# A change to a kernel

A Trainium2 kernel in raw Bass. Each change is traced through the code before it is run; then its result is given, and at the end why.

## The inputs

From the reference program:

~~~python
D_MODEL = 1024
BATCH = 1
SEQ = 256
DEPTH = 1
CHUNK = 64
HEAD_DIM = 64
N_RWKV_HEADS = 8
N_FOX_HEADS = 8
D_RWKV = N_RWKV_HEADS * HEAD_DIM
D_FOX = N_FOX_HEADS * HEAD_DIM
D_MIX = D_RWKV + D_FOX
DECAY_LORA = 64
AAA_LORA = 64
GATE_LORA = 128
R_OFF = 0
K_OFF = D_RWKV
V_OFF = 2 * D_RWKV
WD_OFF = 3 * D_RWKV
AD_OFF = WD_OFF + DECAY_LORA
GD_OFF = AD_OFF + AAA_LORA
RWKV_COLS = GD_OFF + GATE_LORA
FOX_COLS = 4 * D_FOX + N_FOX_HEADS
D_IN = RWKV_COLS + FOX_COLS
Q_BLOCK = 128
N_EXPERTS = 32
TOP_K = 4
D_EXPERT = D_MODEL
SWIGLU_ALPHA = 1.702
SWIGLU_LIMIT = 7.0
EXPERT_BLOCK = 256
NORM_EPS = 1e-6
GN_EPS = 64e-5
N_MOD = 6
kernel_name = 'hybrid_rwkv7_fox_moe_adaln_block'
_drawn_inputs = setup_inputs
def setup_inputs(seed: int = 0):
    key = jax.random.key(seed)
    ks = jax.random.split(key, 32)
    f32 = jnp.float32
    L = DEPTH
    nrm = lambda k, shape, s: jax.random.normal(k, shape, f32) * s
    gain = lambda k, shape: 1.0 + 0.05 * jax.random.normal(k, shape, f32)
    return {
        'x': nrm(ks[0], (BATCH, SEQ, D_MODEL), 1.0),
        'c': nrm(ks[1], (BATCH, D_MODEL), 1.0),
        'w_ada': nrm(ks[2], (L, D_MODEL, N_MOD * D_MODEL), D_MODEL ** -0.5),
        'b_ada': nrm(ks[3], (L, N_MOD * D_MODEL), 0.02),
        'norm1_g': gain(ks[4], (L, D_MODEL)),
        'w_in': nrm(ks[5], (L, D_MODEL, D_IN), D_MODEL ** -0.5),
        'mu_shift': jax.random.uniform(ks[6], (L, RWKV_COLS), f32),
        'w0': jax.random.uniform(ks[7], (L, D_RWKV), f32, -6.0, -1.0),
        'w2': nrm(ks[8], (L, DECAY_LORA, D_RWKV), 0.5 * DECAY_LORA ** -0.5),
        'a0': nrm(ks[9], (L, D_RWKV), 0.5),
        'a2': nrm(ks[10], (L, AAA_LORA, D_RWKV), AAA_LORA ** -0.5),
        'g2': nrm(ks[11], (L, GATE_LORA, D_RWKV), GATE_LORA ** -0.5),
        'k_k': 0.85 + nrm(ks[12], (L, D_RWKV), 0.05),
        'k_a': gain(ks[13], (L, D_RWKV)),
        'r_k': nrm(ks[14], (L, N_RWKV_HEADS, HEAD_DIM), 0.1),
        'gn_w': gain(ks[15], (L, D_RWKV)),
        'gn_b': nrm(ks[16], (L, D_RWKV), 0.02),
        'b_f': jax.random.uniform(ks[17], (L, N_FOX_HEADS), f32, 1.0, 5.0),
        'q_norm_g': gain(ks[18], (L, HEAD_DIM)),
        'k_norm_g': gain(ks[19], (L, HEAD_DIM)),
        'o_norm_g': gain(ks[20], (L, HEAD_DIM)),
        'w_out': nrm(ks[21], (L, D_MIX, D_MODEL), D_MIX ** -0.5),
        'norm2_g': gain(ks[22], (L, D_MODEL)),
        'w_router': nrm(ks[23], (L, D_MODEL, N_EXPERTS), D_MODEL ** -0.5),
        'b_router': nrm(ks[24], (L, N_EXPERTS), 0.01),
        'w_gate_up': nrm(ks[25], (L, N_EXPERTS, D_MODEL, 2 * D_EXPERT), D_MODEL ** -0.5),
        'b_gate_up': nrm(ks[26], (L, N_EXPERTS, 2 * D_EXPERT), 0.02),
        'w_down': nrm(ks[27], (L, N_EXPERTS, D_EXPERT, D_MODEL), D_EXPERT ** -0.5),
        'b_down': nrm(ks[28], (L, N_EXPERTS, D_MODEL), 0.02),
        'final_g': gain(ks[29], (D_MODEL,)),
    }
def setup_inputs(seed=0):
    import zlib
    import numpy as np
    out = dict(_drawn_inputs(seed))
    spreads = {}
    factors = {'gn_w': 2.972,
     'gn_b': 4.077,
     'q_norm_g': 4.365,
     'k_norm_g': 4.3,
     'b_router': 3.106,
     'b_gate_up': 6.822,
     'b_down': 8.0}
    for name, (base, spread) in spreads.items():
        noise = np.random.default_rng([zlib.crc32(name.encode()), seed]).standard_normal(out[name].shape)
        drawn = base * np.exp(spread * noise) if base else spread * noise
        out[name] = jnp.asarray(drawn.astype(out[name].dtype))
    for name, factor in factors.items():
        out[name] = (out[name] * factor).astype(out[name].dtype)
    return out
~~~

## The kernel

This version passes the check below. Parts that the changes do not touch are left out, as marked.

~~~python
import concourse.bass as bass
from concourse import mybir
from contextlib import ExitStack
F32 = mybir.dt.float32
F32R = mybir.dt.float32r
I32 = mybir.dt.int32
I8 = mybir.dt.int8
U32 = mybir.dt.uint32
ALU = mybir.AluOpType
ACT = mybir.ActivationFunctionType
AX = mybir.AxisListType
P = 128
D = 1024
KT = D // P
T = 256
TT = T // P
# ... lines 17 to 19 left out
NC = 512
# ... lines 21 to 23 left out
NE = 32
TOPK = 4
CT = 4
# ... lines 27 to 32 left out
NADA = 6 * D // NC
NROWS = NADA - 4
# ... lines 35 to 57 left out
def build(nc, x, c, w_ada, b_ada, norm1_g, w_in, mu_shift, w0, w2, a0, a2, g2, k_k, k_a, r_k, gn_w,
          gn_b, b_f, q_norm_g, k_norm_g, o_norm_g, w_out, norm2_g, w_router, b_router, w_gate_up,
          b_gate_up, w_down, b_down, final_g, out, dbg=None):
    ctx = ExitStack()
    with ctx:
        sems = {}
        def S(name):
            if name not in sems:
                sems[name] = ctx.enter_context(nc.semaphore(name))
            return sems[name]
# ... lines 68 to 79 left out
        both = Region((nc.sbuf_base + 63) // 64 * 64)
        raw = both("raw", [P, RING, KT, NC])
        ident = both("ident", [P, P])
# ... lines 83 to 89 left out
        shT = both("shT", [P, 2, CT])
# ... lines 91 to 93 left out
        xT = moe("xT", [P, 2, CT, CAP])
# ... lines 95 to 97 left out
        gatehot = moe("gatehot", [P, TT, CT, CAP])
# ... lines 99 to 103 left out
        evg = place("evg", [P, NC], F32, base + 16 * SLOT + SLOT // 2)[0]
# ... lines 105 to 109 left out
        dn2 = [place(f"dn2_{u}", [P, 2 * D], F32, base + n * SLOT)[0] for u, n in enumerate((19, 21, 25))]
        def at_slot(n, name, shape, dt=F32, off=0):
            return place(name, shape, dt, base + n * SLOT + off)[0]
# ... lines 113 to 116 left out
        x_sb = at_slot(4, "x_sb", [P, TT, D])
# ... lines 118 to 127 left out
        loraa = at_slot(16, "loraa", [P, 2, T], off=2048)
# ... lines 129 to 131 left out
        pr = at_slot(17, "pr", [P, 2, 3 * P])
        nBb = at_slot(17, "nBb", [P, NF, P], off=2048)
        e_b = at_slot(18, "e_b", [P, NF, T])
# ... lines 135 to 140 stand in the diff
        g_f = at_slot(19, "g_f", [P, NF, T])
        lora_w = at_slot(20, "lora_w", [P, NC])
        g2_sb = at_slot(20, "g2_sb", [P, NC], off=2048)
        bonus = at_slot(20, "bonus", [P, NF, T])
        first4 = at_slot(21, "first4", [P, NC])
        kinv = at_slot(21, "kinv", [P, T])
        R0 = at_slot(21, "R0", [P, NF, P])
        nBbt = at_slot(21, "nBbt", [P, NC], off=2048)
# ... lines 149 to 151 left out
        Kb = at_slot(24, "Kb", [P, NF, P], off=2048)
        prT = at_slot(24, "prT", [P, 2, 3 * P])
        Vt = at_slot(4, "Vt", [P, TT, NC])
        MV0 = at_slot(5, "MV0", [P, NC])
        MVA = at_slot(10, "MVA", [P, NH, 2, HD])
        Kbt = at_slot(5, "Kbt", [P, NC], off=2048)
# ... lines 158 to 164 left out
        oinv = at_slot(11, "oinv", [P, T], off=2048)
        yinv = at_slot(11, "yinv", [P, T], off=3072)
        ring_at = (nc.sbuf_base + 63) // 64 * 64
        LR = place("LR", [P, NU, 4, P], F32, ring_at + 4 * KT * NC * 4)[0]
        t_at = ring_at + SRING * KT * NC * 4
# ... lines 170 to 186 left out
        csw = tail("csw", [P, KT, CAP + NROWS - 1])
        sumsel = tail("sumsel", [P, NROWS])
        rowv = at_slot(16, "rowv", [NROW, P])
        xsq = at_slot(8, "xsq", [P, TT, D])
# ... lines 191 to 199 left out
        mid4 = tail("mid4", [P, NC])
        TMA = at_slot(0, "TMA", [P, NH, 2, HD])
        TMV0 = at_slot(2, "TMV0", [P, NC], off=2048)
# ... lines 203 to 207 left out
        x1 = at_slot(4, "x1", [P, TT, D])
        gate1 = at_slot(6, "gate1", [P, D])
        shrow = at_slot(9, "shrow", [KT, P])
        scale2 = at_slot(8, "scale2", [P, D])
# ... lines 212 to 218 stand in the diff
        brt = rt("brt", [P, NE])
        logits = rt("logits", [P, TT, NE])
# ... lines 221 to 238 left out
        biasT = at_slot(16, "biasT", [P, NE, 4, 4])
        xtmp = at_slot(23, "xtmp", [P, TT, NC])
        isum = rt("isum", [P, 1])
# ... lines 242 to 247 left out
        x1q = at_slot(16, "x1q", [P, D])
        gate2 = at_slot(8, "gate2", [P, D])
        yo = at_slot(4, "yo", [P, TT, D])
        yq = at_slot(6, "yq", [P, D])
        ss3 = at_slot(7, "ss3", [P, 4])
        rs3 = at_slot(7, "rs3", [P, 2], off=64)
        mod_d = nc.dram_tensor("mod_rows", [4 * D], F32, kind="Internal").ap()
        cum_d = nc.dram_tensor("cum_rows", [NH * T], F32, kind="Internal").ap()
        bank = [ctx.enter_context(nc.psum_tensor(f"bank{i}", [P, NC], F32)) for i in range(8)]
# ... lines 257 to 264 left out
        where = {u: n for n, u in enumerate(stream)}
# ... lines 266 to 269 left out
        place_of = {m: n for n, m in enumerate(ORDER)}
        def used(n):
# ... lines 272 to 274 left out
            return {'ada': (S("ada_used"), j + 1), 'out': (S("wo_mm"), 3 + j)}[kind]
# ... lines 276 to 281 left out
        def gu_src(e, u):
            return gu_view[bass.ds(e, 1), :, u:u + 1, :].rearrange("e p k n -> (e p) (k n)")
        def dn_src(e, u):
# ... lines 285 to 291 stand in the diff
        def dn_slab(u, p):
            return dn2[u][:, :] if p and u < 3 else ring_half(8 + u)
        def dn_in(u, p):
            return S(f"dn_loaded{u}_{p}" if u < 3 else "dn_loaded3")
        def load_gu(sp, e, u, p):
            sp.dma_start(gu_slab(u, p), gu_src(e, u)).then_inc(S(f"gu_loaded{u}_{p}"), 16)
        def load_dn(sp, e, u, p):
            sp.dma_start(dn_slab(u, p), dn_src(e, u)).then_inc(dn_in(u, p), 16)
        last = raw[:, RING_ORDER[0], :, :].rearrange("p k n -> p (k n)")
        fg = last[:, 3 * D:4 * D]
        def pairs(b, at=0):
            first = at + b // 2 * 2 * P + b % 2
            return slice(first, first + 2 * P - 1, 2)
        def halves(half):
            return slice(half * HD, half * HD + HD), slice((1 - half) * HD, (1 - half) * HD + HD)
        def tile_of(h):
            return h // 2, slice(HD * (h % 2), HD * (h % 2) + HD)
# ... lines 309 to 312 left out
        def _(sp):
            sp.dma_start(x_sb[:, :, :], x[0].rearrange("(t p) n -> p t n", p=P)).then_inc(S("x_in"), 16)
            for n, (kind, j) in enumerate(stream):
                if n >= SRING:
                    sp.wait_ge(*used(n - SRING))
                if n == 2:
                    sp.wait_ge(S("rows_in"), 16 * NROWDMA)
                src = {'ada': w_ada, 'in': w_in, 'out': w_out}[kind][0]
                w = min(NC, src.shape[1] - j * NC)
                sp.dma_start(raw[:, slot_of(n), :, 0:w], wview(src)[:, :, j * NC:j * NC + w])\
                  .then_inc(S(f"w_loaded{n % SRING}"), 16)
            ring_free = {1: used(NS - 3), 3: (S("tx_mm"), 3), 4: (S("y_mm"), 3), 5: (S("y_mm"), 3)}
            for cc in range(KT):
                sp.wait_ge(*ring_free[RING_ORDER[cc // 2]])
                load_gu(sp, 0, cc, 0)
# ... lines 328 to 343 stand in the diff
                for u in range(KT):
                    sp.wait_ge(*gu_done(before, u))
                    load_gu(sp, e + 1, u, p)
            def next_dn(e, before, p):
                for u in range(3):
                    sp.wait_ge(*dn_done(before, u))
                    load_dn(sp, e, u, p)
            before = sp.value_load(last_item[0:1, 0:1], min_val=0, max_val=NI)
            next_gu(1, before, 0)
            with sp.Fori(1, NE // 2 - 1) as q:
                for p in range(2):
                    e = 2 * q + p
                    before = sp.value_load(last_item[0:1, bass.ds(e - 2, 1)], min_val=0, max_val=NI)
                    next_dn(e, before, p)
                    before = sp.value_load(last_item[0:1, bass.ds(e - 1, 1)], min_val=0, max_val=NI)
                    next_gu(e, before, 1 - p)
            before = sp.value_load(last_item[0:1, NE - 4:NE - 3], min_val=0, max_val=NI)
            next_dn(NE - 2, before, 0)
            before = sp.value_load(last_item[0:1, NE - 3:NE - 2], min_val=0, max_val=NI)
            next_gu(NE - 2, before, 1)
            next_dn(NE - 1, before, 1)
            before = sp.value_load(last_item[0:1, NE - 2:NE - 1], min_val=0, max_val=NI)
            sp.wait_ge(*gu_done(before, 1))
            sp.dma_start(fg, final_g.partition_broadcast(P)).then_inc(S("end_in"), 16)
            for n in range(2 * TT):
                t, cols = n // 2, slice(n % 2 * NC, (n % 2 + 1) * NC)
                sp.wait_ge(S("out_ready"), n + 1)
                sp.dma_start(out[0, t * P:(t + 1) * P, cols], yo[:, t, cols]).then_inc(S("out_done"), 16)
            sp.wait_ge(S("out_done"), 16 * 2 * TT)
        @block.gpsimd
        def _(pool):
# ... lines 375 to 383 left out
            step(g.memset(ident[:, :], 0.0))
            keep(ident[:, :], [[-1, P]], 0, 1, ALU.not_equal, 1.0)
# ... lines 386 to 395 left out
            for half in range(2):
                rows = slice(half * HD, half * HD + HD)
                step(g.tensor_copy(hsum[:, half:half + 1], blk[:, half * HD:half * HD + 1]))
                step(g.tensor_copy(identd[rows, :], ident[rows, rows]))
            step(g.memset(hsum[:, 2:CAP], 0.0))
            step(g.tensor_scalar(center[:, :], blk[:, :], -1.0 / HD, None, ALU.mult))
            g.tensor_tensor(center[:, :], center[:, :], ident[:, :], ALU.add).then_inc(S("consts"), 1)
            step(g.memset(lev[:, :, :], 0))
            step(g.memset(levT[:, :, :], 0))
            for n, m in enumerate(LEVELS):
# ... lines 406 to 411 left out
            for half in range(2):
                rows = slice(half * HD, half * HD + HD)
# ... lines 414 to 425 left out
            for part in range(4):
                hs = slice(2 * part, 2 * part + 2)
                mask = causal[:, :].unsqueeze(1).to_broadcast([P, 2, P])
                step(g.tensor_tensor(cumm[:, hs, :], cumb[:, hs, 0:P], mask, ALU.add))
                g.tensor_tensor(cumb[:, hs, P:T], cumb[:, hs, P:T], mask, ALU.add).then_inc(S("tiles_ready"), 1)
                pool.wait_ge(S("tiles_ready"), part + 1)
            pool.wait_ge(S("p_mm"), INT)
            g.memset(TF[HD:P, :, 0:HD], 0.0).then_inc(S("tiles_ready"), 1)
            pool.wait_ge(S("tiles_ready"), 5)
# ... lines 435 to 438 left out
            pool.dma_start(wr[:, :, :], wview(w_router[0])).then_inc(S("late2_in"), 16)
            pool.wait_ge(S("mod_out"), 16)
            for n, t in enumerate((gate1, scale2)):
                row = (0, 2)[n]
                pool.dma_start(t[:, :], mod_d[row * D:(row + 1) * D].partition_broadcast(P))\
                    .then_inc(S("late_in"), 16)
            for q in range(CT):
                pool.dma_start(bdn[q * NE:(q + 1) * NE, :], b_down[0]).then_inc(S("late2_in"), 16)
            pool.dma_start(brt[:, :], b_router[0].partition_broadcast(P)).then_inc(S("late2_in"), 16)
            pool.dma_start(shrow[:, :], mod_d[D:2 * D].rearrange("(r p) -> r p", p=P)).then_inc(S("late_in"), 16)
            pool.dma_start(shcol[:, :], mod_d[D:2 * D].rearrange("(p k) -> p k", p=P)).then_inc(S("late_in"), 16)
# ... lines 450 to 456 stand in the diff
                   allow_small_or_imprecise_dtypes=True).then_inc(S("consts"), 1)
            step(g.iota(least[:, :], pattern=[[CAP, MAXB]], base=0, channel_multiplier=0,
# ... lines 459 to 462 left out
            def weigh(i):
# ... lines 464 to 467 left out
                for t in range(TT):
                    ins = g.tensor_tensor(gatehot[:, t, :, :], onehot[:, t, :].unsqueeze(1).to_broadcast([P, CT, CAP]),
                                          gates[:, t, bass.ds(e_i, 1)].unsqueeze(2).to_broadcast([P, CT, CAP]),
# ... lines 471 to 474 left out
            pool.wait_ge(S("moe_free"), 1)
# ... lines 476 to 479 left out
        def _(act_e):
            a = nc.scalar
            nrows = 0
            for name, src in (('c', c[0]), ('norm1_g', norm1_g[0]), ('mu_shift', mu_shift[0]), ('w0', w0[0]),
                              ('a0', a0[0]), ('k_k', k_k[0]), ('k_a', k_a[0]), ('gn_w', gn_w[0]),
                              ('gn_b', gn_b[0]), ('b_ada', b_ada[0, 0:2 * D])):
# ... lines 486 to 510 left out
            act_e.wait_ge(S("ada_used"), 4)
            a.activation(first4[:, :], bank[4][:, :], ACT.Copy).then_inc(S("quarters_ready"), 1)
# ... lines 513 to 570 left out
            act_e.wait_ge(S("ada_used"), 8)
            a.activation(mid4[:, :], bank[4][:, :], ACT.Copy).then_inc(S("quarters_ready"), 1)
            act_e.wait_ge(S("tm_src"), 3)
            act_e.dma_start(brows[:, :], b_ada[0, 2 * D:].rearrange("(r n) -> r n", n=NC)).then_inc(S("brows_in"), 16)
            def take_tm(n):
# ... lines 576 to 579 left out
                a.activation(dst, src, ACT.Copy).then_inc(S("tm_ev"), 1)
# ... lines 581 to 589 left out
            for cc in range(TT):
                act_e.wait_ge(S("mv_mm"), cc + 1)
                dst = MVA[:, :, 0, :] if cc else MV0[:, :].rearrange("p (h v) -> p h v", h=NH)
                a.activation(dst, bank[2 + cc][:, :].rearrange("p (h v) -> p h v", h=NH), ACT.Copy).then_inc(S("mv_ev"), 1)
            take_tile(23)
            root(qkinv, 2 * T, 2)
            def take_x(s):
# ... lines 597 to 599 left out
                rows = slice(0, P) if s < STEPS - 2 else slice(0, HD)
                a.activation(XT_[rows, s % 2, :], bank[4][rows, :], ACT.Copy).then_inc(S("x_ev"), 1)
# ... lines 602 to 613 left out
            def soften(h):
                act_e.wait_ge(S("smax"), h + 1)
                for t in range(TT):
                    cols = slice(0, P) if t == 0 else slice(P, 3 * P)
# ... lines 618 to 620 left out
            def take_prT(h):
# ... lines 622 to 624 left out
                a.activation(prT[:, h % 2, :], bank[5][:, 0:3 * P], ACT.Copy).then_inc(S("prT_ready"), 1)
            for h in range(4):
                soften(h)
                take_x(8 + h)
# ... lines 629 to 635 stand in the diff
                                          (TMA[:, 4:8, :, :].rearrange("p h a v -> p (h a v)"), 7))):
                act_e.wait_ge(S("tx_mm"), n + 1)
                a.activation(dst, bank[b][:, :], ACT.Copy).then_inc(S("tx_ev"), 1)
# ... lines 639 to 641 left out
            a.activation(Z1[:, :, :], bank[4][:, 0:T].rearrange("p (m v) -> p m v", m=NF), ACT.Copy)\
             .then_inc(S("z_ev"), 1)
            for t in range(2):
                act_e.wait_ge(S("y_mm"), 2 + t)
                a.activation(yT[:, 2 * t:2 * t + 2, :], bank[(7, 4)[t]][:, :].rearrange("p (m t) -> p m t", m=2),
                             ACT.Copy).then_inc(S("yT_ready"), 1)
            take_prT(5)
            soften(6)
            for t in range(2):
# ... lines 651 to 656 stand in the diff
            act_e.wait_ge(S("mrows_ready"), 1)
            act_e.dma_start(mod_d.rearrange("(r n) -> r n", n=NC), mrows[:, :]).then_inc(S("mod_out"), 16)
# ... lines 659 to 666 left out
            def take_h2(t, n):
                act_e.wait_ge(S("h2_T"), 2 * t + n + 1)
                a.activation(h2T[:, 4 * n:4 * n + 4, t * P:(t + 1) * P],
                             bank[(0, 1, 0, 1)[2 * t + n]][:, :].rearrange("p (k t) -> p k t", k=4), ACT.Copy)\
# ... lines 671 to 674 left out
            act_e.wait_ge(S("x1_ready"), 2)
# ... lines 676 to 680 left out
            def scale_rows(t):
# ... lines 682 to 684 left out
                a.activation(h2[:, t, :], h2[:, t, :], ACT.Copy, scale=rs2[:, t:t + 1]).then_inc(S("h2_ready"), 1)
            act_e.wait_ge(S("x1_ready"), 3)
            a.activation(x1q[:, 0:NC], x1[:, 1, 0:NC], ACT.Square, accum_out=ss2[:, 1:2]).then_inc(S("ss_ready"), 1)
# ... lines 688 to 690 left out
            act_e.wait_ge(S("x1_ready"), 4)
            a.activation(x1q[:, NC:D], x1[:, 1, NC:D], ACT.Square, accum_out=ss2[:, 2:3]).then_inc(S("ss_ready"), 1)
            act_e.wait_ge(S("ms_ready"), 3)
            a.activation(rs2[:, 1:2], ss2[:, 1:2], ACT.Sqrt).then_inc(S("rms_ready"), 1)
# ... lines 695 to 701 stand in the diff
            i.then_inc(S("tiles_ready"), 1)
            act_e.wait_ge(S("gT_mm"), 1)
            a.activation(gT[:, :], bank[3][:, 0:T], ACT.Copy).then_inc(S("gT_ready"), 1)
            def take_gu(i):
                act_e.wait_ge(S("gu_mm"), 8 * i + 8)
                act_e.wait_ge(S("turned"), i + 1)
                a.activation(evg[:, :], bank[0][:, :], ACT.Copy).then_inc(S("gu_ev"), 1)
            def take_xg(i):
                act_e.wait_ge(S("xg_mm"), i + 1)
                a.activation(xg[:, :], bank[3][:, 0:NQ], ACT.Copy).then_inc(S("xg_ready"), 1)
            def take_scat(i):
# ... lines 713 to 715 left out
                a.activation(scat[:, :], bank[3][:, T:2 * T], ACT.Copy).then_inc(S("scat_ready"), 1)
# ... lines 717 to 724 left out
            def last_slab(e, after):
                act_e.wait_ge(S("dn_mm"), 4 * after)
                load_dn(act_e, e + 1, 3, 0)
            act_e.wait_ge(S("moe_free"), 1)
# ... lines 729 to 731 left out
            a.activation(sig[:, 0, 0, 0:1], ident[:, 0:1], ACT.Silu)
# ... lines 733 to 748 left out
            a.activation(spare[:, :], ident[:, 0:1], ACT.Sqrt)
            act_e.wait_ge(S("scattered"), after + 1)
            def square(n):
                t, cols = n // 2, slice(n % 2 * NC, (n % 2 + 1) * NC)
# ... lines 753 to 764 left out
        def _(dve):
# ... lines 766 to 771 left out
            def ts(out_, in_, s1, s2, op0, op1=None):
                return v.tensor_scalar(out_, in_, s1, s2, op0, op1) if op1 is not None \
                    else v.tensor_scalar(out_, in_, s1, None, op0)
# ... lines 775 to 783 left out
            ts(ss[:, :], ss[:, :], 1.0 / D, NORM_EPS, ALU.mult, ALU.add).then_inc(S("ms_ready"), 1)
            dve.wait_ge(S("rms_ready"), 1)
            step(v.reciprocal(rs[:, :], rs[:, :]))
            for t in range(TT):
                ts(x_sb[:, t, :], x_sb[:, t, :], rs[:, t:t + 1], None, ALU.mult).then_inc(S("xn_ready"), 1)
            dve.wait_ge(S("csig"), 1)
            dve.wait_ge(S("consts"), 2)
            tt(csw[:, :, NROWS - 1], csil[:, :], colof('c', 0, 8), ALU.mult).then_inc(S("csw_ready"), 1)
# ... lines 792 to 794 left out
            v.tensor_copy(hback[:, :].rearrange("p (h c) -> p h c", h=2),
                          sumsel[:, 0:2].unsqueeze(2).to_broadcast([P, 2, HD])).then_inc(S("hback_ready"), 1)
# ... lines 797 to 856 left out
            ts(kinv[:, :], bank[2][:, 0:T], 1e-24, None, ALU.max).then_inc(S("hms"), 1)
# ... lines 858 to 913 left out
            ts(qkinv[:, :], bank[5][:, :], 1.0 / HD, NORM_EPS, ALU.mult, ALU.add).then_inc(S("hms"), 1)
# ... lines 915 to 951 left out
            def weigh(h):
# ... lines 953 to 957 left out
                dve.wait_ge(S("tiles_ready"), h // 2 + 1)
# ... lines 959 to 963 left out
                ts(rmax[:, h % 2, :], rmax[:, h % 2, :], -1.0, None, ALU.mult).then_inc(S("smax"), 1)
# ... lines 965 to 1002 left out
            ts(yinv[:, :], bank[6][:, 0:T], 1.0 / HD, GN_EPS, ALU.mult, ALU.add).then_inc(S("hms"), 1)
# ... lines 1004 to 1012 left out
            for t in range(2):
                dve.wait_ge(S("osq"), t + 1)
                tt(mix_f[:, 2 * t:2 * t + 2, :], pairs_of(2 + t), pf[:, 12 + 2 * t:14 + 2 * t, :], ALU.mult)\
                    .then_inc(S("mixf_ready"), 1)
            dve.wait_ge(S("sums_mm"), 17)
            ts(oinv[:, :], bank[5][:, 0:T], 1.0 / HD, NORM_EPS, ALU.mult, ALU.add).then_inc(S("hms"), 1)
            inverse(oinv, T, 4)
            dve.wait_ge(S("mixf_ready"), 2)
# ... lines 1021 to 1023 left out
            i.then_inc(S("mixf_ready"), 1)
# ... lines 1025 to 1031 left out
            def add_router_rows(n):
                t, j = n // 2, n % 2
                cols = slice(j * NC, (j + 1) * NC)
                dve.wait_ge(S("wo_mm"), n + 1)
# ... lines 1036 to 1038 left out
            def add_mix(n):
                t, j = n // 2, n % 2
                cols = slice(j * NC, (j + 1) * NC)
                step(tt(xtmp[:, 1, :], bank[WO_BANK[n]][:, :], gate1[:, cols], ALU.mult))
                tt(x1[:, t, cols], x1[:, t, cols], xtmp[:, 1, :], ALU.add).then_inc(S("x1_ready"), 1)
# ... lines 1044 to 1046 left out
            add_router_rows(2)
            dve.wait_ge(S("ss_ready"), TT + 1)
            ts(ss2[:, 0:1], ss2[:, 0:1], 1.0 / D, NORM_EPS, ALU.mult, ALU.add).then_inc(S("ms_ready"), 1)
# ... lines 1050 to 1056 stand in the diff
            dve.wait_ge(S("x1_ready"), 4)
            v.memset(evy[:, :], 0.0).then_inc(S("turned"), 1)
            v.memset(scat[:, :], 0.0).then_inc(S("scat_ready"), 1)
            dve.wait_ge(S("ss_ready"), TT + 2)
            step(ts(ss2[:, 1:2], ss2[:, 1:2], 1.0 / D, NORM_EPS, ALU.mult, ALU.add))
# ... lines 1062 to 1066 left out
            stt(ss2[:, 1:2], ss2[:, 2:3], 1.0 / D, ss2[:, 1:2], ALU.mult, ALU.add).then_inc(S("ms_ready"), 1)
# ... lines 1068 to 1087 left out
            v.tensor_reduce(sel[:, :, :], gk[:, :, :, :].rearrange("p t k e -> p t e k"), AX.X, ALU.add)\
                .then_inc(S("sel_ready"), 1)
# ... lines 1090 to 1097 left out
            v.tensor_reduce(gates[:, :, :], gk[:, :, :, :].rearrange("p t k e -> p t e k"), AX.X, ALU.add)\
                .then_inc(S("sel_ready"), 1)
            v.memset(bias_i[:, :, :], 0.0).then_inc(S("moe_free"), 1)
            dve.wait_ge(S("rank_mm"), 1)
# ... lines 1102 to 1106 left out
            step(stt(pos[:, :, :], bexc[:, :].unsqueeze(1).to_broadcast([P, TT, NE]), float(CAP),
                     bank[2][:, 0:TT * NE].rearrange("p (t e) -> p t e", t=TT), ALU.mult, ALU.add))
            step(stt(pos[:, :, :], pos[:, :, :], 1.0, sel[:, :, :], ALU.add, ALU.mult))
            for t in range(TT):
                i = ts(onehot[:, t, :], slots[:, :], pos[:, t, 0:1], None, ALU.is_equal)
            i.then_inc(S("onehot_ready"), 1)
            def take_xT(i):
                dve.wait_ge(S("xT_mm"), i + 1)
                tt(xT[:, :, :, :].rearrange("p b q c -> p (b q) c"),
                   bank[3][:, 0:T].rearrange("p (b q c) -> p (b q) c", b=2, q=CT),
                   shT[:, :, :].rearrange("p b q -> p (b q)").unsqueeze(2).to_broadcast([P, 2 * CT, CAP]), ALU.add)\
                    .then_inc(S("xT_ready"), 1)
            step(ts(icmp[:, :], binc[:, :], iota_p[:, 0:1], None, ALU.is_le))
            step(v.tensor_reduce(isum[:, :], icmp[:, :], AX.X, ALU.add))
            ts(isum[:, :], isum[:, :], float(NE - 1), None, ALU.min).then_inc(S("sel_ready"), 1)
            ts(last_item[:, :], binc[0:1, :], -1.0, None, ALU.add).then_inc(S("items_ready"), 1)
            ts(n_items[:, :], binc[0:1, NE - 1:NE].to_broadcast([1, 2]), float(-NE), None, ALU.add).then_inc(S("items_ready"), 1)
            v.memset(first_item[:, 0:1], 0).then_inc(S("items_ready"), 1)
            v.tensor_copy(first_item[:, 1:NE + 1], binc[0:1, :]).then_inc(S("items_ready"), 1)
            dve.wait_ge(S("bias_T"), 1)
            bT = bank[1][:, :].rearrange("p (s e) -> p s e", e=NE)
            for j in range(4):
                i = ts(biasT[:, :, :, j].rearrange("p e b -> p b e"), bT[:, 4 * j:4 * j + 4, :], float(j // 2),
                       None, ALU.add)
            i.then_inc(S("biasT_ready"), 1)
            take_xT(0)
            dve.wait_ge(S("rank_mm"), 2)
            v.tensor_copy(items[:, :], bank[2][0:1, 3 * P:3 * P + NI + 3]).then_inc(S("items_ready"), 1)
            dve.wait_ge(S("items_ready"), 5)
            dve.wait_ge(S("biasT_ready"), 1)
            dve.wait_ge(S("tiles_ready"), 7)
# ... lines 1138 to 1146 left out
            def select(i):
                e_i = dve.value_load(items[0:1, bass.ds(i + 1, 1)], min_val=0, max_val=NE - 1)
                for t in range(TT):
                    ins = ts(onehot[:, t, :], slots[:, :], pos[:, t, bass.ds(e_i, 1)], None, ALU.is_equal)
                ins.then_inc(S("onehot_ready"), 1)
            def pick_tokens(i, body):
                body.step("slots", ts(slots[:, :], slots[:, :], float(CAP), None, ALU.add))
# ... lines 1154 to 1157 left out
            def pick_bias(i, body):
                e = dve.value_load(items[0:1, bass.ds(i + 1, 1)], min_val=0, max_val=NE - 1)
                body.step("bias", v.tensor_copy(bias_i[:, :, :].rearrange("p b j -> p (b j)"),
                                                biasT[:, bass.ds(e, 1), :, :].rearrange("p e b j -> p (e b j)")))
            turned = bank[2][:, :].rearrange("p (b j c) -> p b j c", b=4, j=4)
            def join(i, body):
# ... lines 1164 to 1168 left out
                ts(gated[:, :, :, :], gated[:, :, :, :], LIMIT, None, ALU.min).then_inc(S("gate_ready"), 1)
                tt(ups[:, :, :, :], turned[:, :, 2:4, :],
                   bias_i[:, :, 2:4].unsqueeze(3).to_broadcast([P, 4, 2, CAP]), ALU.add).then_inc(S("tr_ev"), 1)
            def act(i, body):
                dve.wait_ge(S("tr_ev"), i + 2)
                body.step("clip", ts(ups[:, :, :, :], ups[:, :, :, :], 1.0 - LIMIT, 1.0 + LIMIT, ALU.max, ALU.min))
# ... lines 1175 to 1222 left out
        def _(pe):
            mm, tr = nc.tensor.matmul, nc.tensor.transpose
            pe.wait_ge(S("consts"), 1)
            pe.wait_ge(S("rows_in"), 16 * NROWDMA)
            tr(bank[5][:, 0:NROW], rowv[:, :], ident[0:NROW, 0:NROW]).then_inc(S("rowsT"), 1)
            def ada_rows(j, row, first, last_, b=4):
                n = where[('ada', j)]
                pe.wait_ge(*loaded(n))
                for half in range(2):
                    for q in range(CT):
                        k = CT * half + q
                        i = mm(bank[b][q * CAP:(q + 1) * CAP, :], csw[:, k, NROWS - 1 - row:NROWS - 1 - row + CAP],
                               raw[:, slot_of(n), k, :], start=first and half == 0, stop=last_ and half == 1)
                i.then_inc(S("ada_used"), 1)
# ... lines 1237 to 1247 left out
            pe.wait_ge(S("quarters_ready"), 1)
# ... lines 1249 to 1326 left out
            def build_lr(us):
                pe.wait_ge(S("A_ready"), 1)
                for u in us:
                    cc, (m, rows) = u // NH, tile_of(u % NH)
                    b = bank[4 + u % 4]
                    if u == 0:
                        pe.wait_ge(S("quarters_ready"), 2)
# ... lines 1334 to 1397 left out
            def level_t(s):
# ... lines 1399 to 1401 left out
                for n in range(GU8):
                    u = GU8 * g + n
                    at = slice(n * BLK, (n + 1) * BLK)
# ... lines 1405 to 1436 left out
            turn_tm(6)
            def late_rows(js):
# ... lines 1439 to 1445 stand in the diff
                    n = (t + 1) * P
                    for h in (2 * pair, 2 * pair + 1):
# ... lines 1448 to 1452 left out
            def turn_probs(h):
# ... lines 1454 to 1456 left out
                for b in range(3):
                    i = tr(bank[5][:, b * P:(b + 1) * P], pr[:, h % 2, b * P:(b + 1) * P], ident[:, :])
                i.then_inc(S("pr_T"), 1)
            def attend(h):
                m, rows = tile_of(h)
                pe.wait_ge(S("prT_ready"), h + 1)
                vcols = slice(h * HD, (h + 1) * HD)
# ... lines 1464 to 1477 left out
            def outputs(u, last_):
                cc, h = u // NH, u % NH
                m, rows = tile_of(h)
                vcols = slice(h * HD, (h + 1) * HD)
                o = bank[(7, 4)[m // 2]][rows, (m % 2) * T + cc * P:(m % 2) * T + (cc + 1) * P]
                mm(o, Vt[:, cc, vcols], LR[:, u, 3, :], start=last_ or m % 2 == 0, stop=False)
                return mm(o, (TMA[:, h, 0, :] if cc else TMV0[:, vcols]), LR[:, u, 1, :], start=False, stop=last_)
            scores(0)
# ... lines 1486 to 1492 stand in the diff
                if h >= 2:
                    attend(h - 2)
            level_t(11)
            pe.wait_ge(S("T_up"), 2 + STEPS)
            pe.wait_ge(S("tiles_ready"), 5)
# ... lines 1498 to 1502 left out
            for h in range(NH):
                m, rows = tile_of(h)
                vcols = slice(h * HD, (h + 1) * HD)
# ... lines 1506 to 1528 left out
            pe.wait_ge(S("quarters_ready"), 3)
# ... lines 1530 to 1534 left out
                mm(bank[(7, 4)[t]][:, :], center[:, :], yT[:, 2 * t:2 * t + 2, :].rearrange("p m t -> p (m t)"),
                   start=True, stop=True).then_inc(S("sums_mm"), 1)
            pe.wait_ge(S("ysq_ready"), 2)
# ... lines 1538 to 1544 stand in the diff
            turn_probs(6)
            pe.wait_ge(S("inv_ready"), 3)
            pe.wait_ge(S("mrows_ready"), 1)
# ... lines 1548 to 1564 left out
            pe.wait_ge(S("mixf_ready"), 2)
            mix_out(2, 0).then_inc(S("half_used"), 1)
            pe.wait_ge(S("inv_ready"), 4)
            back_heads(oinv, 0, (1, 5), 17)
            mix_out(3, 0).then_inc(S("half_used"), 1)
            pe.wait_ge(S("mixf_ready"), 3)
            def turn_h2(t, n):
# ... lines 1572 to 1574 left out
                for k in range(4):
                    i = tr(bank[(0, 1, 0, 1)[2 * t + n]][:, k * P:(k + 1) * P],
                           h2[:, t, (4 * n + k) * P:(4 * n + k + 1) * P], ident[:, :])
# ... lines 1578 to 1585 left out
            def open_out(n):
                pe.wait_ge(S("x1_ready"), n + 1)
                i = mm(bank[4 + n][:, :], ident[:, :], x1[:, n // 2, n % 2 * NC:(n % 2 + 1) * NC], start=True, stop=False)
                return i
            for n in range(3):
                mix_out(n, 1).then_inc(S("wo_mm"), 1)
            turn_h2(0, 0)
            turn_h2(0, 1)
            mix_out(3, 1).then_inc(S("wo_mm"), 1)
# ... lines 1595 to 1597 left out
            tr(bank[5][:, NE:NE + KT], shrow[:, :], ident[0:KT, 0:KT])
            mm(bank[5][:, 0:NE], ones[:, :], shw[:, :], start=True, stop=True).then_inc(S("shw_mm"), 1)
            route(0)
# ... lines 1601 to 1610 stand in the diff
            open_out(2)
            pe.wait_ge(S("sel_ready"), 1)
# ... lines 1613 to 1617 left out
            mm(bank[2][:, NE:2 * NE], stri[:, :], sel[:, 1, :], start=False, stop=True)\
                .then_inc(S("rank_mm"), 1)
            open_out(3).then_inc(S("x1_taken"), 1)
            pe.wait_ge(S("sel_ready"), 2)
            for t in range(TT):
                for q in range(CT):
                    i = mm(bank[3][q * NE:(q + 1) * NE, t * P:(t + 1) * P], gates[:, t, :], ident[:, :],
                           start=True, stop=True)
            i.then_inc(S("gT_mm"), 1)
            def gather(i):
                pe.wait_ge(S("onehot_ready"), i + 1)
                if not isinstance(i, int):
                    pe.wait_ge(S("xT_ready"), i)
                    pe.wait_ge(S("scat_ready"), i)
                for t in range(TT):
                    for j in range(CT):
                        g = mm(bank[3][j * CAP:(j + 1) * CAP, 0:NQ], onehot[:, t, :],
                               h2[:, t, j * NQ:(j + 1) * NQ], start=t == 0, stop=t == TT - 1)
                g.then_inc(S("xg_mm"), 1)
            def turn_tokens(i):
                pe.wait_ge(S("xg_ready"), i + 1)
                for b in range(NQ // P):
                    g = tr(bank[3][:, b * P:(b + 1) * P], xg[:, b * P:(b + 1) * P], ident[:, :])
                g.then_inc(S("xT_mm"), 1)
            def turn_gates(i):
                pe.wait_ge(S("gatehot_ready"), i + 1)
                pe.wait_ge(S("xg_ready"), i + 2)
                for t in range(TT):
                    g = tr(bank[3][:, T + t * P:T + (t + 1) * P],
                           gatehot[:, t, :, :].rearrange("p j c -> p (j c)"), ident[:, :])
                g.then_inc(S("st_mm"), 1)
            def gate_up(i, u, p, q):
# ... lines 1650 to 1653 left out
                for j in range(CT):
                    g = mm(bank[0][j * CAP:(j + 1) * CAP, :], xT[:, u % 2, u // 2, :],
                           gu_slab(u, p)[:, j * NC:(j + 1) * NC], start=u == 0, stop=u == KT - 1)
                g.then_inc(S("gu_mm"), 1)
            def down(i, p, q):
                pe.wait_ge(S("aT_ready"), i + 1)
                pe.wait_ge(S("y_ev"), i + 1)
                for u in range(4):
                    pe.wait_ge(dn_in(u, p), 16 * (q + 1) if u < 3 else 16 * (2 * q + p + 1))
                    for k in (2 * u, 2 * u + 1):
                        for j in range(CT):
                            at = (k % 2) * D + j * NQ
# ... lines 1666 to 1668 left out
            def turn(i):
                pe.wait_ge(S("gu_ev"), i + 2)
                pe.wait_ge(S("tr_ev"), i + 1)
                for b in range(4):
                    g = tr(bank[2][:, b * P:(b + 1) * P], evg[:, pairs(b)], ident[:, :])
# ... lines 1674 to 1681 left out
            def scatter_part(part, last_):
                for j in range(CT):
                    t = (j + part) % TT
                    rows = slice(j * CAP, (j + 1) * CAP)
# ... lines 1686 to 1698 stand in the diff
                for half in range(NOUT):
                    q = 2 * t + half
# ... lines 1701 to 1706 stand in the diff
                after = pe.value_load(first_item[0:1, bass.ds(2 * q, 1)], min_val=0, max_val=NI)
                for p in range(2):
                    e, first = 2 * q + p, after
                    after = pe.value_load(first_item[0:1, bass.ds(e + 1, 1)], min_val=0, max_val=NI)
                    with pe.Fori(first, after) as i:
                        for u in range(KT):
                            gate_up(i, u, p, q)
                        gather(i + 1)
# ... lines 1715 to 1717 left out
                        turn_tokens(i + 1)
# ... lines 1719 to 1724 left out
def kernel(**inputs):
# ... lines 1726 to 1734 left out
    args.append(nc.dram_tensor("out", (1, T, D), F32, kind="ExternalOutput").ap())
# ... lines 1736 to 1738 left out
_INS = ['x', 'c', 'w_ada', 'b_ada', 'norm1_g', 'w_in', 'mu_shift', 'w0', 'w2', 'a0', 'a2', 'g2', 'k_k', 'k_a',
        'r_k', 'gn_w', 'gn_b', 'b_f', 'q_norm_g', 'k_norm_g', 'o_norm_g', 'w_out', 'norm2_g', 'w_router',
        'b_router', 'w_gate_up', 'b_gate_up', 'w_down', 'b_down', 'final_g']
~~~

## The check

Each version is built for the chip and then run in the instruction-level simulator with its race detector on. The run must end, and the outputs must be finite and agree with the reference within bounds. A version can fail by a data race, a semaphore race, a deadlock, NaN or inf, wrong values, a read of memory that it has not written, or a refusal by the build. The simulator fills memory that was never written with NaN and refuses most reads of bytes that still belong to an earlier tile.

## Change 1, to the kernel above

~~~diff
--- before.py
+++ after.py
@@ -135,6 +135,7 @@
         mix_f = at_slot(18, "mix_f", [P, NF, T])
         last8 = at_slot(18, "last8", [P, NC])
         mrows = at_slot(18, "mrows", [NROWS, NC])
+        last7 = at_slot(23, "last7", [P, NC])
         brows = at_slot(18, "brows", [NROWS, NC], off=2048)
         lev = at_slot(19, "lev", [P, len(LEVELS), P], I8)
         levT = at_slot(19, "levT", [P, len(LEVELS), P], I8, off=1024)
@@ -212,7 +213,7 @@
         n2g = at_slot(7, "n2g", [P, D])
         h2 = at_slot(10, "h2", [P, TT, D])
         h2T = at_slot(12, "h2T", [P, KT, T])
-        bgu = at_slot(14, "bgu", [NE, 2 * D])
+        bgu = at_slot(9, "bgu", [P, NC], off=2048)
         wr = at_slot(0, "wr", [P, KT, NE])
         bdn = at_slot(1, "bdn", [P, D])
         rt = Region(base + 2 * SLOT)
@@ -285,7 +286,7 @@
             return dn_view[bass.ds(e, 1), :, u:u + 1, :].rearrange("e p u n -> (e p) (u n)")
         def ring_half(cc):
             return raw[:, RING_ORDER[cc // 2], 4 * (cc % 2):4 * (cc % 2) + 4, :].rearrange("p k n -> p (k n)")
-        ODD = (17, 6, 12, 14, 8, 4, 0, 2)
+        ODD = (14, 17, 6, 12, 8, 4, 0, 2)
         odd = [at_slot(n, f"odd{u}", [P, 2 * D]) for u, n in enumerate(ODD)]
         def gu_slab(u, p):
             return odd[u][:, :] if p else ring_half(u)
@@ -328,16 +329,23 @@
             sp.wait_ge(S("mixr_ready"), 1)
             for u in range(2):
                 load_dn(sp, 1, u, 1)
-            for n, u in enumerate((0, 2)):
-                sp.wait_ge(S("half_used"), n + 1)
-                load_dn(sp, 0, u, 0)
+            sp.wait_ge(S("half_used"), 1)
+            load_dn(sp, 0, 0, 0)
+            sp.wait_ge(S("mixf_ready"), 3)
+            load_gu(sp, 1, 0, 1)
+            sp.wait_ge(S("half_used"), 2)
+            load_dn(sp, 0, 2, 0)
             for j, u in enumerate((1, 3)):
                 sp.wait_ge(*used(NS - 2 + j))
                 load_dn(sp, 0, u, 0)
-            free = {17: (S("wo_mm"), 4), 6: (S("x1_ready"), 4), 8: (S("tiles_ready"), 7), 14: (S("bias_T"), 1),
+            free = {17: (S("wo_mm"), 4), 6: (S("x1_ready"), 4), 8: (S("tiles_ready"), 7),
                     12: (S("router_mm"), 1), 4: (S("x1_taken"), 1), 0: (S("init_mm"), 1), 2: (S("items_ready"), 5)}
             for u, n in enumerate(ODD):
+                if u == 0:
+                    continue
                 sp.wait_ge(*free[n])
+                if n == 8:
+                    sp.wait_ge(S("bias_T"), 1)
                 load_gu(sp, 1, u, 1)
             load_dn(sp, 1, 2, 1)
             def next_gu(e, before, p):
@@ -450,7 +458,8 @@
             pool.dma_start(shprod[:, :, :], w_router[0].rearrange("(p k) e -> p k e", p=P)).then_inc(S("late_in"), 16)
             pool.wait_ge(S("shw_ready"), 1)
             pool.dma_start(gate2[:, :], mod_d[3 * D:4 * D].partition_broadcast(P)).then_inc(S("late2_in"), 16)
-            pool.dma_start(bgu[:, :], b_gate_up[0]).then_inc(S("late2_in"), 16)
+            for q in range(CT):
+                pool.dma_start(bgu[q * NE:(q + 1) * NE, :], b_gate_up[0, :, q * NC:(q + 1) * NC]).then_inc(S("late2_in"), 16)
             step(g.memset(stri[:, :], 1.0))
             keep(stri[:, :], [[1, P]], -1, -1)
             g.iota(iota_e[:, :], pattern=[[1, NE]], base=0, channel_multiplier=0,
@@ -629,7 +638,7 @@
                 if h:
                     take_prT(h - 1)
             soften(4)
-            act_e.wait_ge(S("ada_used"), NADA)
+            act_e.wait_ge(S("ada_used"), NADA - 1)
             a.activation(last8[:, :], bank[3][:, :], ACT.Copy).then_inc(S("quarters_ready"), 1)
             take_prT(3)
             for n, (dst, b) in enumerate(((TMV0[:, :], 4), (TMA[:, 0:4, :, :].rearrange("p h a v -> p (h a v)"), 6),
@@ -651,6 +660,8 @@
                 act_e.wait_ge(S("sums_mm"), 12 + t)
                 src = bank[(7, 4)[t]][:, :].rearrange("p (m t) -> p m t", m=2)
                 a.activation(ysq[:, 2 * t:2 * t + 2, :], src, ACT.Square).then_inc(S("ysq_ready"), 1)
+            act_e.wait_ge(S("ada_used"), NADA)
+            a.activation(last7[:, :], bank[0][:, :], ACT.Copy).then_inc(S("quarters_ready"), 1)
             root(yinv, T, 3)
             act_e.wait_ge(S("mod_mm"), 1)
             a.activation(mrows[:, :], bank[0][0:NROWS, :], ACT.Copy).then_inc(S("mrows_ready"), 1)
@@ -695,7 +706,7 @@
             scale_rows(1)
             act_e.wait_ge(S("tdiff"), 1)
             a.activation(texp[:, :, :], texp[:, :, :], ACT.Exp).then_inc(S("texp_ready"), 1)
-            act_e.wait_ge(S("late2_in"), 16 * 8)
+            act_e.wait_ge(S("late2_in"), 16 * 11)
             for j in range(CT):
                 rows = slice(j * CAP, (j + 1) * CAP)
                 i = a.activation(gate2q[rows, :], gate2[rows, j * NQ:(j + 1) * NQ], ACT.Copy, scale=1.0 / ALPHA)
@@ -1050,7 +1061,7 @@
             add_mix(2)
             dve.wait_ge(S("rms_ready"), 2)
             v.reciprocal(rs2[:, 0:1], rs2[:, 0:1]).then_inc(S("rms_ready"), 1)
-            dve.wait_ge(S("late2_in"), 16 * 8)
+            dve.wait_ge(S("late2_in"), 16 * 11)
             tt(bdn[:, :], bdn[:, :], gate2[:, :], ALU.mult).then_inc(S("tiles_ready"), 1)
             add_router_rows(3)
             add_mix(3)
@@ -1439,7 +1450,7 @@
                 for j in js:
                     if j == 4:
                         pe.wait_ge(S("tm_ev"), 7)
-                    ada_rows(4 + j, j, j == 4, j == NROWS - 1, 3)
+                    ada_rows(4 + j, j, j == 4, j == NROWS - 2, 3)
             def scores(pair):
                 pe.wait_ge(S("s_ev"), 2 * pair)
                 for t in range(TT):
@@ -1486,7 +1497,8 @@
             for h in range(1, 5):
                 level_t(6 + h)
                 level_x(7 + h)
-                late_rows((3 + h,))
+                if h < 4:
+                    late_rows((3 + h,))
                 if h % 2 == 0:
                     scores(h // 2)
                 turn_probs(h - 1)
@@ -1538,7 +1550,10 @@
             head_sums(ysq, 6)
             pe.wait_ge(S("brows_in"), 16)
             pe.wait_ge(S("s_ev"), 7)
+            ada_rows(NADA - 1, NROWS - 1, True, True, 0)
+            pe.wait_ge(S("quarters_ready"), 4)
             mm(bank[0][0:NROWS, :], sumsel[:, :], mid4[:, :], start=True, stop=False)
+            mm(bank[0][0:NROWS, :], sumsel[:, :], last7[:, :], start=False, stop=False)
             mm(bank[0][0:NROWS, :], sumsel[:, :], last8[:, :], start=False, stop=False)
             mm(bank[0][0:NROWS, :], ident[0:NROWS, 0:NROWS], brows[:, :], start=False, stop=True).then_inc(S("mod_mm"), 1)
             attend(5)
@@ -1601,10 +1616,11 @@
             turn_h2(1, 1)
             open_out(0)
             route(1).then_inc(S("router_mm"), 1)
-            pe.wait_ge(S("late2_in"), 16 * 8)
+            pe.wait_ge(S("late2_in"), 16 * 11)
             pe.wait_ge(S("h2T_ready"), 4)
             for r in range(16):
-                i = tr(bank[1][:, r * NE:(r + 1) * NE], bgu[:, pairs(r % 4, r // 4 * NC)], ident[0:NE, 0:NE])
+                rows = slice(r // 4 * NE, (r // 4 + 1) * NE)
+                i = tr(bank[1][:, r * NE:(r + 1) * NE], bgu[rows, pairs(r % 4)], ident[rows, rows])
             i.then_inc(S("bias_T"), 1)
             pe.wait_ge(S("tdiff"), 1)
             open_out(1)
@@ -1686,13 +1702,6 @@
                     o = bank[4 + 2 * t + j // 2][:, (j % 2) * NQ:(j % 2 + 1) * NQ]
                     g = mm(o, scat[rows, t * P:(t + 1) * P], evy[rows, :], start=False, stop=last_)
                 return g
-            pe.wait_ge(S("moe_free"), 1)
-            pe.wait_ge(S("h2_ready"), TT)
-            pe.wait_ge(S("gT_ready"), 1)
-            gather(0)
-            pe.wait_ge(S("sel_ready"), 3)
-            mm(bank[2][0:1, 3 * P:4 * P], isum[:, 0:1], ident[:, :], start=True, stop=True).then_inc(S("rank_mm"), 1)
-            turn_tokens(0)
             pe.wait_ge(S("gT_ready"), 1)
             pe.wait_ge(S("tiles_ready"), 7)
             for t in range(TT):
@@ -1701,6 +1710,13 @@
                     rows = slice(q * NE, (q + 1) * NE)
                     mm(bank[4 + q][:, :], gT[rows, t * P:(t + 1) * P], bdn[rows, half * NC:(half + 1) * NC],
                        start=False, stop=False).then_inc(S(("gu_ev", "y_ev", "tr_ev", "init_mm")[q]), 1)
+            pe.wait_ge(S("moe_free"), 1)
+            pe.wait_ge(S("h2_ready"), TT)
+            pe.wait_ge(S("gT_ready"), 1)
+            gather(0)
+            pe.wait_ge(S("sel_ready"), 3)
+            mm(bank[2][0:1, 3 * P:4 * P], isum[:, 0:1], ident[:, :], start=True, stop=True).then_inc(S("rank_mm"), 1)
+            turn_tokens(0)
             pe.wait_ge(S("items_ready"), 4)
             pe.wait_ge(S("biasT_ready"), 1)
             with pe.Fori(0, NE // 2) as q:
~~~

### Trace

1. Hunks in order.
 - `last7`: new [P, NC] tile at slot 23, 2048 bytes.
 - `bgu`: from [NE, 2D] at slot 14 to [P, NC] at slot 9, offset 2048.
 - `ODD`: (14, 17, 6, 12, 8, 4, 0, 2); slab 0 is now slot 14.
 - sp: `load_gu(sp, 1, 0, 1)` issued after `half_used` 1 and `mixf_ready` 3; u = 0 skipped later; slot 8 also waits `bias_T`.
 - pool: four bgu DMAs instead of one, on `late2_in`.
 - ACT: `last8` copy at `ada_used` 11; new `last7` copy of bank 0 at 12, increments `quarters_ready`.
 - `late2_in` waits go from 16*8 to 16*11 on ACT, DVE and PE.
 - PE: bank 3 group stops at j = 6; the last ada row goes to bank 0; one more matmul in the mod sum.
 - PE: bias transposes read bgu row groups into bank 1.
 - PE: `gather(0)`, the item matmul and `turn_tokens(0)` move behind the init matmuls.

2. `late2_in`. Increments: `wr` 1, `bdn` 4, `brt` 1, `gate2` 1, `bgu` 4, a total of 11, so 176. The old total was 1+4+1+1+1 = 8. The three printed full waits all become 16*11 and demand every DMA, so no subset can satisfy them.

3. bgu contents. DMA q puts columns 512q..512q+511 of all 32 experts on partitions 32q..32q+31. For r = 0, rows 0:32 and `pairs(0)` = 0, 2, .. 254; for r = 7, rows 32:64 and `pairs(3)` = 257..511; for r = 15, rows 96:128 and the same columns. The old column start was `r // 4 * NC`, so each r picks the same values. Input [32, 128] and `ident[rows, rows]` [32, 32] give [128, 32], which fits `bank[1][:, r * NE:(r + 1) * NE]`; the diagonal block of ident is an identity. Starts 0/32/64/96 are legal row tiles. Values agree.

4. Do these transposes share a bank across row tiles? Yes: r = 3 runs on row group 0 and r = 4 on row group 32, both into bank 1 on all quadrants, with no wait between. The Trainium skill's PSUM page says that different row tiles may not access one bank at the same time, that it is up to software, and that two such TensorE writes raise the collision on the chip. The printed init matmuls put row group q in bank 4+q, and `scatter_part` alternates t so neighbouring row groups use different banks; the new code does not. It is a real hazard on silicon. The writes themselves are in one engine's program order and to disjoint columns: the TensorE page says MATMULs start and complete in order. Whether the simulator's conflict test covers a pair on one engine is not stated. This stays open as the main risk.

5. bgu's new bytes. SLOT is 4096 bytes (`x_sb`, 8192 bytes, has `x1` over it at slot 4 with `gate1` at 6). `shrow` at slot 9 occupies bytes 0..511, and bgu 2048..4095, so they are disjoint. `xsq` (slots 8 and 9) belongs to the start of the kernel. The DMAs stay behind `shw_ready` 1. The slab at slot 8 covers slots 8 and 9, so it must wait for bgu's reader: `if n == 8: sp.wait_ge(S("bias_T"), 1)`, incremented on transpose r = 15. This closes that reuse; other names in slot 9 are in omitted lines.

6. Early slab in slots 14 and 15. bgu no longer lives there. sp waits `half_used` 1, then `mixf_ready` 3, and starts the load before `half_used` 2. `mixf_ready` reaches 3 only after both `tt(mix_f...)` reads of pf[12..15] and the third increment. Can a matmul of `mix_out(3, 0)` still be running? Yes, since it follows `back_heads(oinv, ...)`; it matters only if its left operand lies in slot 14 or 15. That tile's address and pf's are left out, so nothing is claimed.
 Semaphore side: `gu_loaded0_1` still gets 16 for expert 1, once, as u = 0 is skipped in the later loop.

7. Other ODD slabs. u = 1 to slot 17 waits `wo_mm` 4, after `mix_f` (18) is read; u = 2 to slot 6 waits `x1_ready` 4; u = 3 to slot 12 waits `router_mm`; u = 5, 6 and 7 keep slots and waits. `free[14]` is removed and never looked up, because of the `continue`. Closed.

8. The ada rows. `late_rows` at h = 1, 2, 3 does j = 4, 5, 6 (ada 8, 9, 10); start at j = 4, stop at j = 6 = NROWS - 2. `ada_used` is then 11, what ACT now awaits. `ada_rows(11, 7, True, True, 0)` uses `csw[:, k, 0:32]`; the filled column is NROWS-1 = 7, so row 7 of each 32-row block gets the partial sum and the rest zeros. With start on half 0 for each q, each column quadrant clears its own bits. `last7` therefore has all 128 partitions written. mid4, last7, last8 and brows form one group: start on the first, stop on the last. The sum equals the old one.

9. Bank 0 ordering. PE waits `s_ev` 7 before `ada_rows`, the same wait that guarded the old mod matmul in bank 0. It now also writes the upper quadrants, so the score layout matters; soften(6) on ACT already needed `smax` 7. ACT reads bank 0 after `ada_used` 12, and PE does not restart bank 0 until `quarters_ready` 4. Printed increments of that semaphore are first4, mid4, last8, last7: exactly the fourth. Bank 3 reuse keeps `pe.wait_ge(S("quarters_ready"), 3)`.

10. Is there a cycle? ACT waits `ada_used` 12 after both ysq increments and before `root(yinv, T, 3)`. PE has `ysq_ready` 2, head_sums, brows_in, s_ev 7 and the load of ada 11 ahead of it. brows was issued earlier by ACT, soften(6) precedes, and the weight load depends on an older ring user. None needs `root(yinv)`. sp's ring wait `used(NS - 3)` now fires later, but only expert 0's slabs and later loads stand behind it. No cycle.

11. csw lifetime. It is now read after `tx_mm` and `y_mm`, which sp awaits, behind `used(NS - 3)`, before it refills ring slots 3 to 5. Does csw lie there? sumsel is the next `tail` tile and mid4 comes from the same allocator; the mod matmuls of the unchanged code already read both after those points. The tail address is left out, but neighbours in one region support csw too.
 last7 in slot 23: the later `xtmp` is written after `wo_mm`, which PE reaches after the mod matmuls. Earlier users of slot 23 are left out.

12. Moved gather. The init matmuls wait `gT_ready` 1 and `tiles_ready` 7: five from pool, one from the DVE bdn product, one from ACT's gate2q. None depends on xg or xT. `gather(0)` overwrites bank 3 only after ACT's gT copy. `xg_mm`, `rank_mm` 2 and `xT_mm` still precede `items_ready` 5, so sp and DVE are served, and `init_mm` only comes earlier. The four init increments still precede the expert loop.

13. Weighing. Counts, values and wait order all close. The riskiest new access is the bias transposes into bank 1 from four row groups, a silicon hazard the Trainium skill names; their program order and disjoint columns close it as an ordinary race, and only a dedicated row-tile test would refuse it. Next is the early load into slots 14 and 15, whose guard is `sp.wait_ge(S("mixf_ready"), 3)`. No printed line gives a certain failure, so a pass is forecast with modest confidence.

Verdict before the run: it passes the check (chance of passing: 59 in 100).

### Result

The version failed with a data race.

~~~text
PsumBankConflict: PSUM bank conflict (core 0): PE WRITE(bank1) and the earlier PE WRITE(bank1) both use PSUM bank 1, partitions 0-31, and nothing orders them: the earlier instruction is PE instruction #1260 and engine PE is only synchronized with PE instructions through #1247. PSUM collision: two Tensor Engine matmuls from different row tiles (stationary operands at SBUF partitions 0 and 32, tiling mode 32x128) write the same PSUM bank quadrant (partitions 0-127 and 0-127) without ordering. The PE array runs different row tiles of one tiling mode concurrently; on trn2 this is NRT error 1004 (PSUM_COLLISION) at 4 or more fp32 columns per matmul and silently wrong sums at 1-2 columns.
Prior Instruction I-3765 :  PE Matmult out=[dt.float32@bank1_set+96:[[512, 128], [1, 32]]] in=[dt.float32@ident_50_set:[[128, 32], [1, 32]], dt.float32@bgu_174_set+257:[[512, 32], [2, 128]]] start_tensor_calc=True stop_tensor_calc=True is_transpose=True tile_size=(32, 128) tile_position=(0, 0) 
Current Instruction I-3766 :  PE Matmult out=[dt.float32@bank1_set+128:[[512, 128], [1, 32]]] in=[dt.float32@ident_50_set+4128:[[128, 32], [1, 32]], dt.float32@bgu_174_set+16384:[[512, 32], [2, 128]]] start_tensor_calc=True stop_tensor_calc=True is_transpose=True tile_size=(32, 128) tile_position=(32, 0) 
~~~

## Trying a fix

Step 4 found this fault: I-3765 (r = 3, partition 0) and I-3766 (r = 4, partition 32) both write bank1, unordered. A repair needs one row tile. Full-height transposes supply it without waits; DVE's `bT` must follow the new column order. No other printed place slips likewise.

~~~diff
--- before.py
+++ after.py
@@ -1136,7 +1136,7 @@
             v.tensor_copy(first_item[:, 1:NE + 1], binc[0:1, :]).then_inc(S("items_ready"), 1)
             dve.wait_ge(S("bias_T"), 1)
-            bT = bank[1][:, :].rearrange("p (s e) -> p s e", e=NE)
+            bT = bank[1][:, :].rearrange("p (b j e) -> p b j e", b=4, j=4)
             for j in range(4):
-                i = ts(biasT[:, :, :, j].rearrange("p e b -> p b e"), bT[:, 4 * j:4 * j + 4, :], float(j // 2),
+                i = ts(biasT[:, :, :, j].rearrange("p e b -> p b e"), bT[:, :, j, :], float(j // 2),
                        None, ALU.add)
             i.then_inc(S("biasT_ready"), 1)
@@ -1619,7 +1619,6 @@
             pe.wait_ge(S("late2_in"), 16 * 11)
             pe.wait_ge(S("h2T_ready"), 4)
-            for r in range(16):
-                rows = slice(r // 4 * NE, (r // 4 + 1) * NE)
-                i = tr(bank[1][:, r * NE:(r + 1) * NE], bgu[rows, pairs(r % 4)], ident[rows, rows])
+            for b in range(4):
+                i = tr(bank[1][:, b * P:(b + 1) * P], bgu[:, pairs(b)], ident[:, :])
             i.then_inc(S("bias_T"), 1)
             pe.wait_ge(S("tdiff"), 1)
~~~

Each of four transposes now reads all 128 partitions of `bgu`, so no two use different row tiles. Column 128b + 32j + e holds expert e, chunk j, `pairs(b)`, which `bT[:, :, j, :]` reads in the shape [P, 4, NE] that `biasT` expects. Semaphore counts stay. The risk left is a fault that this one hid: the early load into slot 14, or the moved `gather(0)`. A pass is likely. Chance of passing: 80 in 100.

The patched version passed the check.

The run confirms that full-height transposes with the new `bT` view pass the check with right values; the patched version was not run on a chip. It cures the fault and gives up only the row-sliced transposes: the packed `bgu`, the early load and the moved `gather(0)` stay, and no hunk was run alone. "A repair needs one row tile" is too strong: separate banks, or a wait between row groups, would also do.

## Why change 1 failed

The deciding rule comes from the Trainium skill's PSUM page: software must order writes from different row tiles of one tiling mode into one bank quadrant, and disjoint columns do not help. In the unchanged kernel `bgu` was `[NE, 2 * D]`, so all sixteen transposes used partitions 0 to 31, one row tile. A chip would meet the fault too: that page gives error 1004 at 4 or more fp32 columns, and each write has 32.

The trace in hindsight. Step 4 found the place, the pair r = 3 and r = 4, and the rule, then left it open because "Whether the simulator's conflict test covers a pair on one engine is not stated". Step 13 called it the riskiest access, yet set it aside with "their program order and disjoint columns close it as an ordinary race". That does not answer the hazard. The same PSUM page reports the error for two TensorE writes from different row tiles of one tiling mode, and the TensorE page shows matmuls of different row groups overlapping, about 4 ns between starts; finishing in order does not keep them apart.

The init matmuls, with row group q in `bank[4 + q]`, which step 4 itself cited, showed that the kernel there puts row tiles in separate banks. With the rule that step 4 named, that should have made a failure the forecast. Step 13's "No printed line gives a certain failure" is false: the printed loop of sixteen transposes is the line that failed.

Step 6 left the early load into slots 14 and 15 open, because the addresses it needed are in left-out lines. The patched version keeps that load unchanged and passes in the simulator.

To carry over. When an operand is repacked so that successive matmuls or transposes start at different SBUF row groups, check that no two writes from different row tiles of one tiling mode reach one PSUM bank quadrant without a wait or an explicit drain that orders them; program order on PE and disjoint columns do not separate them.
